# A change to a kernel

A Trainium2 kernel in Tile. Each change is traced through the code before it is run; then its result is given, and at the end why.

## The inputs

From the reference program:

~~~python
D_MODEL = 2048
BATCH = 1
SEQ = 512
DEPTH = 1
CONV_WIDTH = D_MODEL // 2
CONV_KERNEL = 31
ATTN_WIDTH = D_MODEL - CONV_WIDTH
N_HEADS = 16
HEAD_DIM = ATTN_WIDTH // N_HEADS
MIX_WIDTH = CONV_WIDTH + ATTN_WIDTH
DILATED_PATTERNS = ((128, 1), (512, 4), (2048, 16))
SPLITS = (CONV_WIDTH, CONV_WIDTH, CONV_WIDTH, ATTN_WIDTH, ATTN_WIDTH, ATTN_WIDTH, ATTN_WIDTH)
IN_WIDTH = sum(SPLITS)
SPLIT_POINTS = tuple(int(i) for i in np.cumsum(SPLITS)[:-1])
RMS_EPS = 1e-6
LN_EPS = 1e-5
MASK_VALUE = -1e30
kernel_name = "hybrid_conformer_conv_dilated_attn"
_drawn_inputs = setup_inputs
def setup_inputs(seed: int = 0) -> dict:
    key = jax.random.key(seed)
    ks = jax.random.split(key, 13)
    f32 = jnp.float32
    nrm = lambda k, shape, scale: jax.random.normal(k, shape, f32) * scale
    return {
        "x": nrm(ks[0], (BATCH, SEQ, D_MODEL), 1.0),
        "norm_g": 1.0 + nrm(ks[1], (DEPTH, D_MODEL), 0.02),
        "w_in": nrm(ks[2], (DEPTH, D_MODEL, IN_WIDTH), D_MODEL ** -0.5),
        "conv_w": nrm(ks[3], (DEPTH, CONV_KERNEL, CONV_WIDTH), CONV_KERNEL ** -0.5),
        "conv_b": nrm(ks[4], (DEPTH, CONV_WIDTH), 0.01),
        "conv_norm_g": 1.0 + nrm(ks[5], (DEPTH, CONV_WIDTH), 0.02),
        "conv_norm_b": nrm(ks[6], (DEPTH, CONV_WIDTH), 0.01),
        "conv_pw_w": nrm(ks[7], (DEPTH, CONV_WIDTH, CONV_WIDTH), CONV_WIDTH ** -0.5),
        "conv_pw_b": nrm(ks[8], (DEPTH, CONV_WIDTH), 0.01),
        "q_norm_g": 1.0 + nrm(ks[9], (DEPTH, HEAD_DIM), 0.02),
        "k_norm_g": 1.0 + nrm(ks[10], (DEPTH, HEAD_DIM), 0.02),
        "w_out": nrm(ks[11], (DEPTH, MIX_WIDTH, D_MODEL), MIX_WIDTH ** -0.5),
    }
def setup_inputs(seed=0):
    import zlib
    import numpy as np
    out = dict(_drawn_inputs(seed))
    spreads = {}
    factors = {'norm_g': 6.809,
     'conv_b': 36.335,
     'conv_norm_g': 33.959,
     'conv_norm_b': 64.0,
     'conv_pw_b': 52.396,
     'q_norm_g': 8.0,
     'k_norm_g': 8.0}
    for name, (base, spread) in spreads.items():
        noise = np.random.default_rng([zlib.crc32(name.encode()), seed]).standard_normal(out[name].shape)
        drawn = base * np.exp(spread * noise) if base else spread * noise
        out[name] = jnp.asarray(drawn.astype(out[name].dtype))
    for name, factor in factors.items():
        out[name] = (out[name] * factor).astype(out[name].dtype)
    return out
~~~

## The kernel

This version passes the check below. Parts that the changes do not touch are left out, as marked.

~~~python
import math
from contextlib import ExitStack
import numpy as np
import concourse.bass as bass
import concourse.tile as tile
from concourse import mybir
from concourse._compat import with_exitstack
F32 = mybir.dt.float32
R32 = mybir.dt.float32r
F16 = mybir.dt.float16
BF16 = mybir.dt.bfloat16
I32 = mybir.dt.int32
AF = mybir.ActivationFunctionType
OP = mybir.AluOpType
AX = mybir.AxisListType
P = 128
S = 512
D = 2048
C = 1024
KC = D // P
NT = S // P
TAPS = 31
DH = 64
RING = 8
PARTS = 4
FIRST = 2
SLOTS = 35
LP = 4
H = S // 2
WARM = 9
KU = 4
PERIOD = {0: 32, 1: 32}
PHASE = 2
START = 180
NORM_FROM = 37
PACE = 1230
RMS_EPS = 1e-6
LN_EPS = 1e-5
QK_SHIFT = 10
P_SHIFT = 14
V_SHIFT = 13
G_SHIFT = 8
TOP = 15
GROUPS = [("vg", 0), ("vg", 1), ("vg", 2), ("vg", 3), ("q", 0), ("k", 0), ("v", 0), ("bg", 0), ("q", 1), ("k", 1), ("v", 1),
          ("ag", 0), ("ag", 1), ("bg", 1), ("pw", 0), ("pw", 1)]
GROUPS += [(kind, g) for kind in ("wb", "wa") for g in range(4)]
OUT_K = {"wb": (2,), "wa": (3, 0, 1)}
SEVEN = (("vg", 3), ("q", 0), ("v", 0))
LAST_SEVEN = SEVEN[-1]
SUM_FROM = 58
SUM_STEP = 10
PACE_2 = 1480
MEASURE = 12
IN_W1 = [g for g in GROUPS if g[0] in ("vg", "q", "k", "v", "ag", "bg")]
def count_table():
    d = 384 + np.arange(P)[:, None] - np.arange(S)[None, :]
    n = np.zeros(d.shape)
    for window, step in ((128, 1), (512, 4), (2048, 16)):
        n += (d >= 0) & (d <= window) & (d % step == 0)
    return np.where(n > 0, np.log(np.maximum(n, 1.0)), -1e30).astype(np.float32)
class Weighed:
    def __init__(self, engine):
        self.engine, self.load = engine, 0.0
    def __getattr__(self, name):
        def call(out, src, *args, **kw):
            n = max(math.prod(a.shape[1:]) for a in (out, src) if hasattr(a, "shape"))
            self.load += (START if n >= H else START // 2) + n * 25 // 24
            return getattr(self.engine, name)(out, src, *args, **kw)
        return call
@with_exitstack
def layer(ctx: ExitStack, tc: tile.TileContext, xt, w1, w2, w3, g_in, conv_w, conv_b,
          ln_g, ln_b, pw_b, q_g, k_g, table, out):
    nc = tc.nc
    A, G, T = nc.scalar, nc.gpsimd, nc.tensor
    V = Weighed(nc.vector)
    pool = lambda name, bufs, **kw: ctx.enter_context(tc.tile_pool(name=name, bufs=bufs, **kw))
    PS = bass.MemoryType.PSUM
    const = pool("const", 1)
    raw_pool = pool("raw", RING)
    part_pool = pool("parts", PARTS)
    slots = pool("slots", SLOTS)
    tmp = pool("tmp", 4)
    small = pool("small", 4)
    wide = pool("wide", 8)
    att = pool("att", 4)
    lin_ps = pool("lin_ps", LP, space=PS)
    s_ps = pool("s_ps", 8 - LP, space=PS)
    ctx.enter_context(tc.manual_schedule())
    def slot(name):
        return slots.tile([P, S], F32, name=name, tag="slot")
    def wide_tile(name, shape, dt):
        return wide.tile(shape, dt, name=name, tag="wide")
    def temp(name, dt=F32, shape=None):
        return tmp.tile(shape or [P, S], dt, name=name, tag="tmp")
    def col(name, **kw):
        return small.tile([P, 1], F32, name=name, **kw)
    calendar = {}
    clock = [-1]
    def after(n, fn):
        calendar.setdefault(clock[0] + max(n, 1), []).append(fn)
    ones = const.tile([P, P], F32, name="ones")
    V.memset(ones, 1.0)
    ones16 = const.tile([P, P], BF16, name="ones16")
    V.memset(ones16, 1.0)
    gcol = const.tile([P, KC], F32, name="gcol")
    nc.scalar.dma_start(gcol, g_in)
    A.activation(small.tile([P, 1], F32, name="warm", bufs=1), ones[:, 0:1], AF.Copy)
    cw = const.tile([P, 8, TAPS], F32, name="cw")
    cb = const.tile([P, 8], F32, name="cb")
    lng = const.tile([P, 8], F32, name="lng")
    lnb = const.tile([P, 8], F32, name="lnb")
    pwb = const.tile([P, 8], F32, name="pwb")
    qg = const.tile([P, DH], F32, name="qg")
    kg = const.tile([P, DH], F32, name="kg")
    tab = const.tile([P, S], F32, name="tab")
    wz = const.tile([P, P], F16, name="wz")
    G.memset(wz, 0.0)
    wps = s_ps.tile([P, S], F32, name="ps_s")
    for _ in range(WARM):
        T.matmul(wps, wz, wz[:, None, :].to_broadcast([P, NT, P]), start=True, stop=True)
    half = const.tile([P, 1], F32, name="half")
    G.memset(half, -0.5)
    jp = temp("jp", I32, [P, P])
    G.iota(jp, pattern=[[1, P]], base=0, channel_multiplier=-1)
    ident = const.tile([P, P], F16, name="ident")
    V.tensor_scalar(ident, jp, 0.0, None, op0=OP.is_equal)
    def load_consts():
        for t, src in ((cw, conv_w), (cb, conv_b), (lng, ln_g), (lnb, ln_b), (pwb, pw_b), (tab, table)):
            nc.sync.dma_start(t, src)
        for t, src in ((qg, q_g), (kg, k_g)):
            nc.sync.dma_start(t, src.partition_broadcast(P))
    gmax = const.tile([P, 1], F32, name="gmax")
    ginv = const.tile([P, 1], F32, name="ginv")
    gp = qg
    sc = const.tile([P, 1], F32, name="sc")
    nsc = const.tile([P, 1], F32, name="nsc")
    def rsqrt(ap):
        G.tensor_tensor(ap, ap, half.to_broadcast(list(ap.shape)), op=OP.pow)
    def pow2_floor(ap):
        V.tensor_scalar(ap.bitcast(I32), ap.bitcast(I32), 0x7F800000, None, op0=OP.bitwise_and)
    def score_consts():
        V.tensor_mul(gp, qg, kg)
        V.tensor_reduce(gmax, gp, axis=AX.X, op=OP.max, apply_absolute_value=True)
        V.tensor_scalar(gmax, gmax, 1e-30, None, op0=OP.max)
        pow2_floor(gmax)
        V.reciprocal(ginv, gmax)
        V.tensor_scalar(gp, gp, ginv, None, op0=OP.mult)
        f = 2.0 ** (-2 * QK_SHIFT) * DH ** -0.5
        V.tensor_scalar(sc, gmax, f, None, op0=OP.mult)
        V.tensor_scalar(nsc, gmax, -f, None, op0=OP.mult)
        V.tensor_scalar(tab, tab, ginv, 1.0 / f, op0=OP.mult, op1=OP.mult)
    junk = const.tile([P, KU * S], mybir.dt.uint8, name="junk")
    def row_squares(src, acc, n, scale=1.0):
        with nc.allow_low_precision(reason="a bound"):
            A.activation(junk[:, :n], src, AF.Square, scale=scale, accum_out=acc)
    def bound(name, sums, done, top=TOP):
        bufs = 8 if name == "w" else 1
        scale = small.tile([P, 1], F32, name=f"{name}s", bufs=bufs)
        inv = small.tile([P, 1], F32, name=f"{name}i", bufs=bufs)
        n = sums.shape[-1]
        def sum_up():
            ps = s_ps.tile([P, S], F32, name="ps_s")
            T.matmul(ps[:, 0:n], ones16, sums, start=True, stop=True)
            V.tensor_reduce(scale, ps[:, 0:n], axis=AX.X, op=OP.add)
            G.tensor_scalar(scale, scale, 1e-30, 2.0 ** (-2 * top), op0=OP.max, op1=OP.mult)
            rsqrt(scale)
        def finish():
            pow2_floor(scale)
            V.reciprocal(inv, scale)
            done(scale, inv)
        after(2, sum_up)
        after(4, finish)
    gs = const.tile([P, KC], F32, name="gs")
    xinv = const.tile([P, 1], F32, name="xinv")
    def x_consts():
        gsq = small.tile([P, 1], BF16, name="gsq", bufs=1)
        row_squares(gcol, gsq, KC)
        def done(scale, inv):
            V.tensor_scalar(gs, gcol, scale, None, op0=OP.mult)
            V.tensor_copy(xinv, inv)
        after(2, lambda: bound("g", gsq, done, G_SHIFT))
    scales = {}
    def u_consts():
        usq = small.tile([P, 2], BF16, name="usq", bufs=1)
        row_squares(lng, usq[:, 0:1], 8, scale=33.0 * 2 ** 0.5)
        row_squares(lnb, usq[:, 1:2], 8, scale=2 ** 0.5)
        after(2, lambda: bound("u", usq, lambda s, i: scales.update(u=(s, i))))
    units = []
    for kind, g in GROUPS:
        if kind == "pw":
            units += [(w2, g, p, kind, g) for p in range(8 // KU)]
        elif kind in OUT_K:
# ... lines 193 to 201 left out
    def load(i, cuts=(0, KU)):
        if i < len(units):
            w, g, p = units[i][:3]
            raw[i] = raw_pool.tile([P, KU, S], F32, name="wf")
            for a, b in zip(cuts, cuts[1:]):
                load_part(i, a, b)
    def load_part(i, a, b):
        w, g, p = units[i][:3]
        nc.sync.dma_start(raw[i][:, a:b, :], w[g, :, p * KU + a:p * KU + b, :])
    def measure(i):
        if n_exact <= i < len(units):
# ... lines 213 to 215 left out
            if group not in sums:
                sums[group] = small.tile([P, len(mine)], BF16, name="wsum")
# ... lines 218 to 223 left out
    def exact_hi(n):
        i, k = divmod(n, KU)
        wt = parts[i, k] = part_pool.tile([P, 2, S], R32, name="wr", tag="part")
        A.activation(wt[:, 0], raw[i][:, k], AF.Copy)
    def exact_lo(n):
        i, k = divmod(n, KU)
        wt = parts[i, k]
        V.tensor_tensor(wt[:, 1], raw[i][:, k], wt[:, 0].bitcast(F32), op=OP.subtract)
        if k == KU - 1:
            raw.pop(i)
            load(i + RING)
            after(max(6, 32 - 3 * i - 5 * (8 - RING)), lambda: measure(i + RING))
    def split_hi(i):
        if i < n_plain:
            parts[i] = [part_pool.tile([P, KU, S], F16, name=n, tag="part") for n in ("wh", "wl")]
            A.activation(parts[i][0], raw[i], AF.Copy, scale=wscale[units[i][3:]][0])
    def of_next(i):
        return units[min(i + 4, len(units) - 1)][3:]
    def split_lo(i):
        if i < n_plain:
            wh, wl = parts[i]
            V.scalar_tensor_tensor(wl, raw.pop(i), wscale[units[i][3:]][0], wh, op0=OP.mult, op1=OP.subtract)
            load(i + RING)
            after(11 if of_next(i) in SEVEN else 9, lambda: measure(i + RING))
    def split16(src, scale, name):
        t = slots.tile([P, 2, S], F16, name=name, tag="slot")
        A.activation(t[:, 0, :], src, AF.Copy, scale=scale)
        after(1, lambda: V.scalar_tensor_tensor(t[:, 1, :], src, scale, t[:, 0, :], op0=OP.mult, op1=OP.subtract))
        return t[:, 0, :], t[:, 1, :]
    xr, xraw, x16 = {}, {}, {}
    xacc = slot("xacc")
    def fetch_x(k):
        xraw[k] = slot("x")
        nc.sync.dma_start(xraw[k], xt[k * P:(k + 1) * P, :])
    def split_x(k):
# ... lines 259 to 262 left out
        elif k < 8:
            t = att.tile([P, 2, S], R32, name="xr", tag="att")
            h, l = t[:, 0, :], t[:, 1, :]
        else:
            h, l = (slots.tile([P, S], R32, name=n, tag="slot") for n in ("hh", "hl"))
        g = gcol[:, k:k + 1]
        A.activation(h, x, AF.Copy, scale=g)
        V.scalar_tensor_tensor(l, x, g, h.bitcast(F32), op0=OP.mult, op1=OP.subtract)
        xr[k] = (h, l)
    def square_x(k):
        if k == 0:
            A.activation(xacc, xraw[k], AF.Square)
        else:
            t = temp("xsq")
            A.activation(t, xraw[k], AF.Square)
            V.tensor_tensor(xacc, xacc, t, op=OP.add)
    def norm_x(k):
        t = xn[k] = slot("xn")
        V.scalar_tensor_tensor(t, xraw.pop(k), gs[:, k:k + 1], rrow, op0=OP.mult, op1=OP.mult)
        n = slots.tile([P, 2, S], F16, name="x16", tag="slot")
        x16[k] = (n[:, 0, :], n[:, 1, :])
        after(1, lambda: A.activation(n[:, 0, :], t, AF.Copy))
        after(3, lambda: V.tensor_tensor(n[:, 1, :], t, n[:, 0, :], op=OP.subtract))
    xn, tx, tx_pair = {}, {}, []
    def sum_x(j):
# ... lines 288 to 291 left out
        if j % 2 == 0:
            tx_pair[:] = [p.tile([P, 2, 2, 2, H], F16, name="tx", tag=tag) for p, tag in ((wide, "wide"), (att, "att"))]
# ... lines 294 to 298 left out
        both = lambda t: t.rearrange("p (n t) -> p n t", n=2)
        def high():
            for t, s in zip(to, (t12, t34)):
                A.activation(t[:, :, 0], both(s), AF.Copy)
        def low():
            for t, s in zip(to, (t12, t34)):
                V.tensor_tensor(t[:, :, 1], both(s), t[:, :, 0], op=OP.subtract)
        after(1, high)
        after(2, low)
    rstd = const.tile([P, NT], F32, name="rstd")
    rrow = slot("rrow")
    def token_rsqrt(acc, n, eps, c, row):
        pt = s_ps.tile([P, S], F32, name="ps_s")
# ... lines 312 to 323 left out
        ps = s_ps.tile([P, S], F32, name="ps_s")
        for i, d in enumerate(diag):
            T.matmul(ps, ones.bitcast(R32), d, start=i == 0, stop=i == 1)
        A.activation(row, ps, AF.Copy)
    def tri(ps, a, b, first, last, more=False):
        (ah, al), (bh, bl) = a, b
        T.matmul(ps, ah, bh, start=first, stop=False, skip_group_check=more)
        T.matmul(ps, ah, bl, start=False, stop=False, skip_group_check=more)
        T.matmul(ps, al, bh, start=False, stop=last, skip_group_check=more)
    u, cv, bg, ag = {}, {}, {}, {}
    vs = {}
    oscale, glu, escale, agw = {}, {}, {}, {}
    def evac_scale(group):
        if group not in escale:
            other = {"pw": "u", "wa": "yab", "wb": "yb0"}.get(group[0])
            e = escale[group] = small.tile([P, 1], F32, name="esc")
            G.tensor_tensor(e, wscale[group][1], scales[other][1] if other else xinv, op=OP.mult)
        return escale[group]
# ... lines 342 to 346 left out
            def finish():
                V.tensor_mul(t, t, u.pop((i, 0)))
                u[i] = u.pop((i, 1))
# ... lines 350 to 367 left out
                V.scalar_tensor_tensor(t, ps, evac_scale(("vg", g)), glu.pop(i), op0=OP.mult, op1=OP.mult)
    def evac_gate(store, group, m, ps):
        if group == ("ag", 0):
            if m % 2 == 0:
                agw[m // 2] = wide_tile("ag2", [P, 2, S], F32)
            t = agw[m // 2][:, m % 2, :]
        else:
            t = slot("gate")
        A.activation(t, ps, AF.Silu, scale=evac_scale(group))
        store[4 * group[1] + m] = t
    by_block = lambda t: t.rearrange("p (b d) -> p b d", d=P)
    def turn_qk(to, t, src):
        nc.sync.dma_start(to[:, :, :, t * P:(t + 1) * P].rearrange("p d h t -> p (d h) t"),
                          src.rearrange("p d h t -> p (d h t)"), transpose=True)
    by_head = lambda t: t.rearrange("p (h d) -> p h d", d=DH)
    def norm_qk(store, z, sq, n, to):
        ss = small.tile([P, 8], F32, name="ss")
        got = {}
        def reduce():
            V.reduce_sum(ss, by_head(sq), axis=AX.X)
            f = 2.0 ** (-2 * QK_SHIFT)
            V.tensor_scalar(ss, ss, f / DH, f * RMS_EPS, op0=OP.mult, op1=OP.add)
            rsqrt(ss)
        def scale():
            V.tensor_mul(by_head(z), by_head(z), ss[:, :, None].to_broadcast([P, 8, DH]))
        def high():
            got["hl"] = temp("qhl", F16, [P, NT, 2, P])
            A.activation(got["hl"][:, :, 0], by_block(z), AF.Copy)
        def low():
            hl_t = got["hl"]
            V.tensor_tensor(hl_t[:, :, 1], by_block(z), hl_t[:, :, 0], op=OP.subtract)
            if store not in qk:
                qk[store] = [wide_tile("qk4", [P, 2, 2, S], F16) for _ in range(2)]
            to(qk[store], hl_t)
        for m, fn in zip(n, (reduce, scale, high, low)):
            after(m, fn)
    qk = {}
    def evac_qk(half_i, t, ps, is_k):
        r = evac_scale(("k" if is_k else "q", half_i))
        z = slot("z")
        sq = temp("sq")
        if is_k:
            V.scalar_tensor_tensor(by_head(z), by_head(ps), r, gp[:, None, :].to_broadcast([P, 8, DH]),
                                   op0=OP.mult, op1=OP.mult)
        else:
            A.activation(z, ps, AF.Copy, scale=r)
        A.activation(sq, ps, AF.Square, scale=r)
        n = [2, 6 + 4 * t, 7 + 4 * t, 9 + 4 * t]
        if is_k and ("v", half_i) in SEVEN:
            n = [4 + 5 * (t > 0), 10 + 2 * t + 2 * (t > 0), 11 + 2 * t + 2 * (t > 0), 13 + 2 * t + 2 * (t > 0)]
        norm_qk(("k" if is_k else "q", half_i), z, sq, n,
                lambda to, src: [turn_qk(to[x], t, src[:, 2 * x:2 * x + 2]) for x in range(2)])
    vscale = {}
    def begin_v(half_i):
        e = evac_scale(("v", half_i))
        osc = oscale[half_i] = small.tile([P, 1], F32, name="osc", bufs=2)
        G.tensor_scalar(osc, e, 2.0 ** (V_SHIFT - P_SHIFT), None, op0=OP.mult)
        vs[half_i] = [wide_tile("v2", [P, 2, 8, 2 * DH], F16) for _ in range(NT // 2)]
    def evac_v(half_i, t, ps):
        if t == 0:
            begin_v(half_i)
        to = vs[half_i][t // 2][:, t % 2]
        A.activation(to[:, :, :DH], by_head(ps), AF.Copy, scale=2.0 ** -V_SHIFT)
        after(2, lambda: V.scalar_tensor_tensor(to[:, :, DH:], by_head(ps), 2.0 ** -V_SHIFT, to[:, :, :DH],
                                                op0=OP.mult, op1=OP.subtract))
    u16 = {}
    def conv():
        for i0 in range(0, 8, 2):
            while i0 + 1 not in u:
                yield 1
            for i in (i0, i0 + 1):
                cv[i] = slot("cv")
                A.activation(cv[i], u[i], AF.Identity, scale=cw[:, i, TAPS - 1:TAPS], bias=cb[:, i:i + 1])
            yield 2
            for j in range(TAPS - 2, -1, -1):
                d = TAPS - 1 - j
                for i in (i0, i0 + 1):
                    V.scalar_tensor_tensor(cv[i][:, d:], u[i][:, :S - d], cw[:, i, j:j + 1], cv[i][:, d:],
                                           op0=OP.mult, op1=OP.add)
                    yield 0
            u.pop(i0), u.pop(i0 + 1)
            if i0 == 0:
                acc = slot("lnacc")
                V.tensor_add(acc, cv[0], cv[1])
            elif i0 < 6:
                for i in (i0, i0 + 1):
                    V.tensor_add(acc, acc, cv[i])
                    yield 0
        wait[1] = True
        for i in (6, 7):
            V.tensor_add(acc, acc, cv[i])
        yield 3
        while any(0 <= clock[0] - n < 8 for n in at_pair.values()):
            yield 1
        mean = s_ps.tile([P, S], F32, name="ps_s")
        T.matmul(mean, ones, acc, start=True, stop=True)
        yield 1
        mean_sb = temp("mean")
        A.activation(mean_sb, mean, AF.Copy, scale=1.0 / C)
        acc = None
# ... lines 468 to 486 left out
        c = small.tile([P, NT], F32, name="lncol")
# ... lines 488 to 503 left out
    WIDTH = [P * (i + 1) for i in range(NT)]
    FROM = [sum(WIDTH[:i]) for i in range(NT)]
    ALL = sum(WIDTH)
    def put_y(part, i, y):
        whole, n, at = ("b0", 4, i) if part == "b0" else ("ab", 12, i + 8 * (part == "b1"))
        if whole not in ysum:
            ysum[whole] = small.tile([P, n], BF16, name=f"ysum{whole}", bufs=1)
# ... lines 511 to 513 left out
            def done(s, v):
                scales["yb0"] = (s, v)
                for k in range(n):
                    after(1 + 2 * k, lambda k=k: y16.update({k + 8: split16(yf["b0"].pop(k), s, "y16")}))
# ... lines 518 to 533 left out
        def rest():
            V.tensor_add(t2, b22, t1)
            V.tensor_sub(t4, b21, t2)
# ... lines 537 to 539 left out
    def y_parts(s, v):
        scales["yab"] = (s, v)
        place = {}
        def block(name, k):
            with_ = {"b11": "t4", "b21": "t1", "t3": "t2", "t4c": "t3c", "t2c": "t1c"}.get(name)
            if name == "b22":
                if k % 2 == 0:
                    place["b22", k // 2] = slots.tile([P, 2, 2, H], F16, name="y16", tag="slot")
                t = place["b22", k // 2][:, k % 2]
            elif with_:
                place[with_, k] = slots.tile([P, 2, 2, H], F16, name="y16", tag="slot")
# ... lines 551 to 557 left out
        def plain(k):
            t = slots.tile([P, 2, S], F16, name="y16", tag="slot")
            src = yf["b1"].pop(k)
            y16[12 + k] = (t[:, 0], t[:, 1])
            for b, f in ((1, 0), (2, H)):
                if k >= 2 or b == 1:
                    tparts[f"b{k // 2 + 1}{b}c", k % 2] = (t[:, 0, f:f + H], t[:, 1, f:f + H])
            A.activation(t[:, 0], src, AF.Copy, scale=s)
            after(1, lambda: V.scalar_tensor_tensor(t[:, 1], src, s, t[:, 0], op0=OP.mult, op1=OP.subtract))
        n = 1
        for name in ("b11", None, "t4", "b21", "t1", "t3", "t2", "b22", "t4c", "t3c", "t2c", "t1c"):
            for k in range(2 if name and name[-1] == "c" else 4):
                after(n, lambda name=name, k=k: block(name, k) if name else plain(k))
                n += 1
    def gate_o(i):
        if i in ob and i in bg:
            y = bg.pop(i)
            V.scalar_tensor_tensor(y, ob.pop(i), oscale[i // 4], y, op0=OP.mult, op1=OP.mult)
            put_y(f"b{i // 4}", i % 4, y)
    def two_heads(pair):
        hf, p4 = divmod(pair, 4)
        halves = (slice(0, DH), slice(DH, P))
        st = [small.tile([P, 4 * NT], F32, name=f"st{a}") for a in range(2)]
        top, neg, total, root = ([t[:, j * NT:(j + 1) * NT] for t in st] for j in range(4))
        x = [att.tile([P, ALL], F32, name="sx", tag="att") for _ in range(2)]
        got = {}
        def scores(tiles):
            ps = {}
            for group in tiles:
                for a in range(2):
                    bank = s_ps.tile([P, S], F32, name="ps_s")
                    for n, i in enumerate(group):
                        f = sum(WIDTH[j] for j in group[:n])
                        ps[i, a] = bank[:, f:f + WIDTH[i]]
            order = [i for group in tiles for i in group]
            for i in order:
                w = WIDTH[i]
                for n, (q, k) in enumerate(((0, 0), (0, 1), (1, 0))):
                    for a, rows in enumerate(halves):
                        T.matmul(ps[i, a], qk["q", hf][p4 // 2][rows, p4 % 2, q, i * P:w],
                                 qk["k", hf][p4 // 2][rows, p4 % 2, k, :w], start=n == 0, stop=n == 2)
            for i in order:
                w = WIDTH[i]
                for a in range(2):
                    V.tensor_tensor_reduce(x[a][:, FROM[i]:FROM[i] + w], ps[i, a], tab[:, S - w:], scale=1.0, scalar=-3e38,
                                           op0=OP.add, op1=OP.max, accum_out=top[a][:, i:i + 1])
        def shift(a):
            V.tensor_scalar(neg[a], top[a], nsc, None, op0=OP.mult)
        def exps(a, i):
            xi = x[a][:, FROM[i]:FROM[i] + WIDTH[i]]
            A.activation(xi, xi, AF.Exp, scale=sc, bias=neg[a][:, i:i + 1], accum_out=total[a][:, i:i + 1])
        def roots(a):
            V.tensor_scalar(total[a], total[a], 2.0 ** -P_SHIFT, None, op0=OP.mult)
            V.reciprocal(root[a], total[a])
        def high(a, i):
            if i == 0:
                got["p", a] = att.tile([P, 2 * ALL], F16, name="hl", tag="att")
            xi = x[a][:, FROM[i]:FROM[i] + WIDTH[i]]
            hi, r = got["p", a][:, FROM[i]:FROM[i] + WIDTH[i]], root[a][:, i:i + 1]
            A.activation(hi, xi, AF.Copy, scale=r)
        def low(a, i):
            hi, lo = (got["p", a][:, f + FROM[i]:f + FROM[i] + WIDTH[i]] for f in (0, ALL))
            V.scalar_tensor_tensor(lo, x[a][:, FROM[i]:FROM[i] + WIDTH[i]], root[a][:, i:i + 1], hi,
                                   op0=OP.mult, op1=OP.subtract)
        def turn(a):
            got["t", a] = att.tile([P, 2 * ALL // P, P], F16, name="pt", tag="att")
            nc.sync.dma_start(got["t", a], got["p", a], transpose=True)
        def values():
            got["o"] = po = s_ps.tile([P, S], F32, name="ps_o", tag="ps_s")
            for i in range(NT):
                for j in range(i + 1):
                    for n, (vp, pp) in enumerate(((0, 0), (1, 0), (0, 1))):
                        for a, rows in enumerate(halves):
                            T.matmul(po[rows, i * P:(i + 1) * P],
                                     vs[hf][j // 2][:, j % 2, 2 * p4 + a, vp * DH:(vp + 1) * DH],
                                     got["t", a][:, pp * (ALL // P) + FROM[i] // P + j, :],
                                     start=j == n == 0, stop=j == i and n == 2)
        def put():
            if pair in bg:
                ob[pair] = got["o"]
            else:
                ob[pair] = slot("opair")
                A.activation(ob[pair], got["o"], AF.Copy)
            gate_o(pair)
        plan = [(0, lambda: scores(((3,),))), (3, lambda: scores(((0, 2), (1,))))]
        for a, e in ((0, 7), (1, 11)):
            h = (13, 18)[a]
            plan += [(6, lambda a=a: shift(a)), (e + 4, lambda a=a: roots(a)), (h + 6, lambda a=a: turn(a))]
            for i in range(NT):
                plan += [(e, lambda a=a, i=i: exps(a, i))]
                plan += [(h + i // 2, lambda a=a, i=i: high(a, i)), (h + 3 + i // 2, lambda a=a, i=i: low(a, i))]
        return plan, values, put
    at_pair, to_come = {}, {}
    def end_pair(pair):
        for fn in to_come.pop(pair, ()):
            fn()
    def attention(hf):
        start = max(clock[0] + 28, max(at_pair.values(), default=0) + PERIOD[0])
        start += (PHASE - start) % 8
        for p4 in range(4):
            at_pair[4 * hf + p4] = start + p4 * PERIOD[hf]
            def begin(pair=4 * hf + p4):
                end_pair(pair - 1)
                plan, values, put = two_heads(pair)
                to_come[pair] = values, put
                for n, fn in plan:
                    if n == 0:
                        fn()
                    else:
                        after(n, fn)
                after(PERIOD[hf], lambda: end_pair(pair))
            after(at_pair[4 * hf + p4] - clock[0], begin)
    def evac(group, m, ps):
        kind, g = group
        i = 4 * g + m
        if kind == "vg":
            evac_vg(g, m, ps)
        elif kind == "bg":
            evac_gate(bg, group, m, ps)
            after(1, lambda: gate_o(i))
        elif kind == "ag":
            evac_gate(ag, group, m, ps)
        elif kind in "qk":
            evac_qk(g, m, ps, kind == "k")
        elif kind == "v":
            evac_v(g, m, ps)
        elif kind == "pw":
            t = temp("ya")
            V.tensor_scalar(t, ps, evac_scale(group), pwb[:, i:i + 1], op0=OP.mult, op1=OP.add)
            y = ag.pop(i)
            def gate():
                V.tensor_mul(y, y, t)
                put_y("a", i, y)
            after(1, gate)
        elif kind == "wb":
            r = res[i // 2][:, i % 2]
            V.scalar_tensor_tensor(r, ps, evac_scale(group), r, op0=OP.mult, op1=OP.add)
    res = {}
    rows_of = lambda t, j: t[2 * j * P:2 * (j + 1) * P].rearrange("(m p) t -> p m t", p=P)
    def fetch_res(j):
        if j < 6:
            res[j] = wide_tile("res", [P, 2, S], F32)
        else:
            res[j] = att.tile([P, 2, S], F32, name="res", tag="att")
        nc.sync.dma_start(res[j], rows_of(xt, j))
    convolution = conv()
    wait = [0, False]
    def run_conv():
        pace = PACE_2 if 0 < min(at_pair.values(), default=0) <= clock[0] else PACE
        V.load = min(max(V.load - pace, -pace), 4 * pace)
        wait[0] -= 1
        while (V.load < 0 or wait[1]) and wait[0] <= 0:
            n = next(convolution, 1)
            if n:
                wait[0] = n
    banks = {}
    def exact_matmuls(n):
# ... lines 715 to 717 left out
        group = units[i][3:]
# ... lines 719 to 722 left out
        for m, a, b in terms[6 * second:][:6]:
            if k == 0 and a == b == 0:
                banks[group, m] = lin_ps.tile([P, S], F32, name="ps_l")
# ... lines 726 to 729 left out
    def slot_matmuls(i, m, half_i):
        kind, g = group = units[i][3:]
        first_u, last_u = i == of_group[group][0], i == of_group[group][-1]
        if first_u and half_i == 0:
            banks[group, m] = lin_ps.tile([P, S], F32, name="ps_l")
# ... lines 735 to 748 left out
    LENGTH = (22, 21, 21, 21)
    BEGIN = [8 * n_plain + sum(LENGTH[:g]) for g in range(5)]
    SUMS = {"s3": ("a11", "a21"), "s2": ("a21", "a22"), "s4": ("a22", "a12")}
    PLACE = {"s1": "a11", "s3": "a21", "s2": "a22", "s4": "a12"}
    wparts, plain_w, last, negative = {}, [], [], {}
    split = [set() for _ in range(4)]
    def seven_parts(g):
        if g == 4:
            return []
        of = of_group["wa", g]
        def block(name):
            b = PLACE.get(name[:2] if name[0] == "s" else "", name[:3])
            t = raw[of[0]][:, 2 * (b[2] == "2"):][:, :2] if name[-1] == "c" else raw[of[1 if b[2] == "1" else 2]]
            return t[:, :, H * (b[1] == "2"):][:, :, :H]
        def add(name):
            c = name[2:]
            if name[:2] == "s1":
                V.tensor_tensor(block("a11" + c), block("a22" + c), block("a11" + c), op=OP.subtract)
            elif c and g == 2:
                x, to = SUMS[name[:2]]
                V.tensor_tensor(block(to + c), block(to + c), block(x + c), op=OP.add)
            else:
                x, to = SUMS[name[:2]]
                nc.gpsimd.dma_start(block(to + c), block(x + c), accum_op=OP.add)
        done = split[g]
        def hi(name):
            if name[-1] == "c":
                t = slots.tile([P, 2, 2, H], F16, name="wsc", tag="slot")
            else:
                t = part_pool.tile([P, 2, KU, H], F16, name="ws", tag="part")
            wparts[g, name] = t
            A.activation(t[:, 0], block(name), AF.Copy, scale=wscale["wa", g][0])
        def lo(name):
            t = wparts[g, name]
            V.scalar_tensor_tensor(t[:, 1], block(name), wscale["wa", g][0], t[:, 0], op0=OP.mult, op1=OP.subtract)
            done.add(name)
            if done >= {"s1", "s3"} and of[1] in raw:
                free(of[1])
            if done >= {"s2", "s4"} and of[2] in raw:
                free(of[2])
            if done >= {"s1c", "s2c", "s3c", "s4c"}:
                free(of[0])
        def free(i):
            raw.pop(i)
            if i + RING < len(units):
                load(i + RING)
                after(9, lambda: measure(i + RING))
        def plain_hi():
            if not plain_w:
                plain_w.extend(att.tile([P, KU, S], F16, name=n, tag="att") for n in ("wh", "wl"))
            A.activation(plain_w[0], raw[of[0]], AF.Copy, scale=wscale["wa", g][0])
        def plain_lo():
            V.scalar_tensor_tensor(plain_w[1], raw[of[0]], wscale["wa", g][0], plain_w[0], op0=OP.mult, op1=OP.subtract)
            free(of[0])
# ... lines 803 to 809 left out
        plan = []
# ... lines 811 to 813 left out
        plan = [(n, lambda name=name, fn=fn: fn(name)) for n, name, fn in plan + adds]
        return plan if g else [(-8, plain_hi), (-6, plain_lo)] + plan
    def both_scales(g):
        if g not in negative:
            e = evac_scale(("wa", g))
            ne = small.tile([P, 1], F32, name="nesc")
            G.tensor_scalar(ne, e, -1.0, None, op0=OP.mult)
            negative[g] = e, ne
        return negative[g]
    def seven_products(g):
        e, ne = both_scales(g)
        bank = lambda pool, name: pool.tile([P, 2, H], F32, name=name, tag=name)
        ps, got = {}, {}
# ... lines 827 to 835 left out
        def spot(name, m):
            if name not in ps:
                pool, tag = (s_ps, "ps_s") if name in ("x", "z") + ("p6",) * (g > 0) else (lin_ps, "ps_l")
                ps[name] = [pool.tile([P, 2, H], F32, name=tag, tag=tag) for _ in range(3 if (g, name) == (3, "z") else 1)]
            if len(ps[name]) == 1:
                return ((ps[name][0][:, m], slice(0, H)),)
            return tuple((t[:, 0, :to - f], slice(f, to)) for t, (mt, f, to) in zip(ps[name], LAST_3) if mt == m)
# ... lines 843 to 857 left out
        def into(block, name, scale=e):
            V.scalar_tensor_tensor(r[block], ps[name][0], scale, r[block], op0=OP.mult, op1=OP.add)
        def add(block, t, op=OP.add):
            V.tensor_tensor(r[block], r[block], t, op=op)
        def store(block, m=slice(0, 2), f=0, to=H, queue=nc.sync):
            a, b = (int(c) - 1 for c in block)
            queue.dma_start(rows_of(out, 2 * g + a)[:, m, b * H + f:b * H + to], r[block][:, m, f:to])
        def alone():
            s = got["s"] = temp("p1", shape=[P, 2, H])
            A.activation(s, ps["p1"][0], AF.Copy, scale=e)
        def less(t, name, minus):
            V.scalar_tensor_tensor(t, ps[name][0], e, minus, op0=OP.mult, op1=OP.subtract)
        def both():
            q = got["s"]
            less(q, "p6", q)
            h = temp("p67", shape=[P, 2, H])
            V.scalar_tensor_tensor(h, ps["p7"][0], e, q, op0=OP.mult, op1=OP.add)
            add("12", q, OP.subtract)
            for block in ("22", "21"):
                add(block, h)
                if g == 0 or block == "21":
                    store(block)
        def end(m, f, to, queue=nc.sync):
            for t, tokens in spot("z", m):
                if tokens.start == f and tokens.stop == to:
                    o = r["12"][:, m, tokens]
                    V.scalar_tensor_tensor(o, t, e, o, op0=OP.mult, op1=OP.add)
            store("12", slice(m, m + 1), f, to, queue)
        def final():
            into("12", "z")
            store("12")
# ... lines 889 to 910 left out
    IN_SUMS = {"s1": ("a22", "a21"), "s2": ("a21", "a11"), "s4": ("a11", "a12")}
    IN_PLACE = {"s1": "a21", "s2": "a11", "s3": "a21", "s4": "a12"}
    ORDER = (("A", "a11", "b11"), ("C", "a12", "b21"), ("B", "s1", "t1"), ("A", "s2", "t2"), ("D", "a22", "t4"),
             ("A", "s3", "t3"), ("B", "s4", "b22"))
    def input_products(i0):
        kind, g = group = units[i0][3:]
        by_token = kind in ("q", "k", "v")
        weights, bank, got, done, free = {}, {}, {}, set(), set()
        e = {}
        def block(name, pair):
            b = IN_PLACE.get(name, name)
            return raw[i0 + 2 * pair + (b[2] == "2")][:, :, H * (b[1] == "2"):][:, :, :H]
        def add(name, pair):
            if name == "s3":
                V.tensor_tensor(block("a21", pair), block("a11", pair), block("a22", pair), op=OP.subtract)
            else:
                x, to = IN_SUMS[name]
                nc.gpsimd.dma_start(block(to, pair), block(x, pair), accum_op=OP.add)
        def hi(name, pair):
            t = weights[name, pair] = part_pool.tile([P, 2, KU, H], F16, name="ws", tag="part")
            A.activation(t[:, 0], block(name, pair), AF.Copy, scale=wscale[group][0])
        def lo(name, pair):
            t = weights[name, pair]
            V.scalar_tensor_tensor(t[:, 1], block(name, pair), wscale[group][0], t[:, 0], op0=OP.mult, op1=OP.subtract)
            done.add((name, pair))
            for j in range(4):
                mine = ("s4", "a22") if j % 2 else ("s2", "s3")
                if all((n, j // 2) in done for n in mine) and all(m in free for m in range(j)) and j not in free:
                    free.add(j)
                    raw.pop(i0 + j)
                    load(i0 + j + RING)
                    after(MEASURE + (0, -1, 2, 3)[j], lambda j=j: measure(i0 + j + RING))
        def x_part(name, pair, k):
            if name[0] == "t":
                n = int(name[1]) - 1
                t = tx[4 * pair + k][n // 2][:, n % 2]
                return t[:, 0], t[:, 1]
            f = H * (name[2] == "2")
            return [t[:, f:f + H] for t in x16[8 * pair + 4 * (name[1] == "2") + k]]
        def product(n, pair, m):
            to, w, x = ORDER[n]
            if to not in bank:
                bank[to] = lin_ps.tile([P, 2, H], F32, name="ps_l", tag="ps_l")
# ... lines 954 to 962 left out
        def scales_of():
            if kind == "v":
                e.update(p=2.0 ** -V_SHIFT, n=-2.0 ** -V_SHIFT)
                return
            p = evac_scale(group)
            n = small.tile([P, 1], F32, name="nesc")
            G.tensor_scalar(n, p, -1.0, None, op0=OP.mult)
            e.update(p=p, n=n)
        flat = lambda name: bank[name].rearrange("p m t -> p (m t)")
        def copy(to, name, by="p"):
            got[to] = slot("cb")
            A.activation(got[to], flat(name), AF.Copy, scale=e[by])
        def joint(to, name, other, by="p"):
            got[to] = got.pop(other)
            V.scalar_tensor_tensor(got[to], flat(name), e[by], got[to], op0=OP.mult, op1=OP.add)
            bank.pop(name)
        def fourth():
            p5 = got.pop("p5")
            got["22"] = got.pop("nw")
            V.tensor_tensor(got["22"], got["22"], p5, op=OP.subtract)
        count = [0]
        def out(name):
# ... lines 985 to 989 left out
            if kind == "vg":
                i = 2 * g + x
                A.activation(pair[:, 0], pair[:, 0], AF.Sigmoid)
                if i not in u_part:
                    u_part[i] = slot("u")
                def mul():
                    V.tensor_mul(u_part[i][:, z * H:(z + 1) * H], pair[:, 1], pair[:, 0])
                    halves[i] = halves.get(i, 0) + 1
                    if halves[i] == 2:
                        u[i] = u_part.pop(i)
                after(1, mul)
            elif kind == "v":
                if n == 0:
                    begin_v(g)
                to = vs[g][z][:, :, 4 * x:4 * x + 4]
                src = t.rearrange("p (m h d) -> p m h d", m=2, d=DH)
                A.activation(to[:, :, :, :DH], src, AF.Copy)
                after(2, lambda: V.tensor_tensor(to[:, :, :, DH:], src, to[:, :, :, :DH], op=OP.subtract))
            else:
                sq = temp("sq")
                A.activation(sq, t, AF.Square)
                if kind == "k":
                    V.tensor_mul(by_head(t), by_head(t), gp[:, None, :].to_broadcast([P, 8, DH]))
                def to(store, src):
                    for m in range(2):
                        turn_qk(store[x], 2 * z + m, src[:, 2 * m:2 * m + 2])
                norm_qk(group, t, sq, (2, 5, 6, 8), to)
        plan = [(2, scales_of), (4, lambda: copy("p1", "A")), (8, lambda: joint("11", "C", "p1")),
                (17 if kind == "v" else 9, lambda: out("11")), (12, lambda: copy("p5", "B")), (16, lambda: copy("u2", "A")),
                (20, lambda: (copy("u", "D", "n"), bank.pop("D"))), (24, lambda: copy("nw", "A", "n")), (24, lambda: joint("21", "A", "u", "n")),
                (25, fourth), (25, lambda: out("21")), (26, lambda: out("22")), (28, lambda: joint("12", "B", "u2")),
                (29, lambda: out("12"))]
# ... lines 1022 to 1031 left out
                    def matmuls(n=n, pair=pair, m=m):
                        product(n, pair, m)
                    plan.append((4 * n + 2 * pair + m, matmuls))
        return plan
    u_part, halves = {}, {}
    for i in range(4):
        raw[i] = raw_pool.tile([P, KU, S], F32, name="wf")
# ... lines 1039 to 1079 left out
    def due_now():
        return [fn for n in sorted(n for n in calendar if n <= clock[0]) for fn in calendar.pop(n)]
    for i in range(n_plain):
        kind, g = group = units[i][3:]
        if group in SEVEN:
            if i == of_group[group][0]:
                plan = ahead.pop(i) + later
                later = []
                n_next = i + 4
                if units[n_next][3:] in SEVEN:
                    ahead[n_next] = input_products(n_next)
                    plan += [(n + 28, fn) for n, fn in ahead[n_next] if n < 0]
# ... lines 1092 to 1138 left out
        for n, (m, hf) in enumerate(order):
# ... lines 1140 to 1152 left out
        plan = seven_parts(g) + [(n + LENGTH[g], fn) for n, fn in seven_parts(g + 1)] + seven_products(g)
# ... lines 1154 to 1165 left out
_INS = ["xt", "w1", "w2", "w3", "g_in", "conv_w", "conv_b", "ln_g", "ln_b", "pw_b", "q_g", "k_g", "table"]
def kernel(x, norm_g, w_in, conv_w, conv_b, conv_norm_g, conv_norm_b, conv_pw_w, conv_pw_b,
# ... lines 1168 to 1180 left out
    of = {"q": q, "k": k, "v": v, "ag": a_gate, "bg": b_gate}
    order += [of[kind][:, (lo, hi)[g]] for kind, g in IN_W1 if kind != "vg"]
    tiled = lambda ws: c(np.stack([w.reshape(-1, P, S).transpose(1, 0, 2) for w in ws]))
    halves = lambda w, n: [w[:, i * S:(i + 1) * S] for i in range(n)]
# ... lines 1185 to 1200 left out
    args = [nc.dram_tensor(f"{n}_dram", arrays[n].shape, F32, kind="ExternalInput").ap() for n in _INS]
    args.append(nc.dram_tensor("out_dram", (D, S), F32, kind="ExternalOutput").ap())
# ... lines 1203 to 1207 left out
~~~

## The check

Each version is built for the chip and then run in the instruction-level simulator with its race detector on. The run must end, and the outputs must be finite and agree with the reference within bounds. A version can fail by a data race, a semaphore race, a deadlock, NaN or inf, wrong values, a read of memory that it has not written, or a refusal by the build. The simulator fills memory that was never written with NaN and refuses most reads of bytes that still belong to an earlier tile. Tile gives a tile its slot at its first write; tiles of one tag take their slots in the order in which the code first writes them, while other ready work may be reordered; a deadlock over slots is found when the kernel is built.

## Change 1, to the kernel above

~~~diff
--- before.py
+++ after.py
@@ -24,15 +24,19 @@
 RING = 8
 PARTS = 4
 FIRST = 2
-SLOTS = 35
+SLOTS = 33
 LP = 4
 H = S // 2
 WARM = 9
 KU = 4
-PERIOD = {0: 32, 1: 32}
+PERIOD = 28
 PHASE = 2
 START = 180
 NORM_FROM = 37
+BY_SUMS = {2: 13, 4: 13, 6: 13}
+STEP = 3
+SUMS_FROM = 70
+SLOW = (("q", 0),)
 PACE = 1230
 RMS_EPS = 1e-6
 LN_EPS = 1e-5
@@ -41,11 +45,11 @@
 V_SHIFT = 13
 G_SHIFT = 8
 TOP = 15
-GROUPS = [("vg", 0), ("vg", 1), ("vg", 2), ("vg", 3), ("q", 0), ("k", 0), ("v", 0), ("bg", 0), ("q", 1), ("k", 1), ("v", 1),
+GROUPS = [("vg", 0), ("vg", 1), ("vg", 2), ("vg", 3), ("q", 0), ("k", 0), ("bg", 0), ("v", 0), ("q", 1), ("k", 1), ("v", 1),
           ("ag", 0), ("ag", 1), ("bg", 1), ("pw", 0), ("pw", 1)]
 GROUPS += [(kind, g) for kind in ("wb", "wa") for g in range(4)]
 OUT_K = {"wb": (2,), "wa": (3, 0, 1)}
-SEVEN = (("vg", 3), ("q", 0), ("v", 0))
+SEVEN = (("vg", 3), ("q", 0), ("bg", 0), ("v", 0))
 LAST_SEVEN = SEVEN[-1]
 SUM_FROM = 58
 SUM_STEP = 10
@@ -79,6 +83,8 @@
     raw_pool = pool("raw", RING)
     part_pool = pool("parts", PARTS)
     slots = pool("slots", SLOTS)
+    taps = pool("taps", 3)
+    scratch = pool("scratch", 6, space=bass.MemoryType.DRAM)
     tmp = pool("tmp", 4)
     small = pool("small", 4)
     wide = pool("wide", 8)
@@ -149,10 +155,10 @@
         V.tensor_scalar(sc, gmax, f, None, op0=OP.mult)
         V.tensor_scalar(nsc, gmax, -f, None, op0=OP.mult)
         V.tensor_scalar(tab, tab, ginv, 1.0 / f, op0=OP.mult, op1=OP.mult)
-    junk = const.tile([P, KU * S], mybir.dt.uint8, name="junk")
+    junk = const.tile([P, 1], mybir.dt.uint8, name="junk")
     def row_squares(src, acc, n, scale=1.0):
         with nc.allow_low_precision(reason="a bound"):
-            A.activation(junk[:, :n], src, AF.Square, scale=scale, accum_out=acc)
+            A.activation(junk.to_broadcast([P, n]), src, AF.Square, scale=scale, accum_out=acc)
     def bound(name, sums, done, top=TOP):
         bufs = 8 if name == "w" else 1
         scale = small.tile([P, 1], F32, name=f"{name}s", bufs=bufs)
@@ -413,7 +419,7 @@
             A.activation(z, ps, AF.Copy, scale=r)
         A.activation(sq, ps, AF.Square, scale=r)
         n = [2, 6 + 4 * t, 7 + 4 * t, 9 + 4 * t]
-        if is_k and ("v", half_i) in SEVEN:
+        if is_k and half_i == 0:
             n = [4 + 5 * (t > 0), 10 + 2 * t + 2 * (t > 0), 11 + 2 * t + 2 * (t > 0), 13 + 2 * t + 2 * (t > 0)]
         norm_qk(("k" if is_k else "q", half_i), z, sq, n,
                 lambda to, src: [turn_qk(to[x], t, src[:, 2 * x:2 * x + 2]) for x in range(2)])
@@ -431,16 +437,43 @@
         after(2, lambda: V.scalar_tensor_tensor(to[:, :, DH:], by_head(ps), 2.0 ** -V_SHIFT, to[:, :, :DH],
                                                 op0=OP.mult, op1=OP.subtract))
     u16 = {}
+    far_sums = {}
+    def tap_sums():
+        for i0, count in BY_SUMS.items():
+            while i0 + 1 not in u:
+                yield 1
+            for i in (i0, i0 + 1):
+                far_sums[i, "at"] = scratch.tile([P, S], F32, name="far")
+            for d in range(count + 1):
+                for i in (i0, i0 + 1):
+                    t = taps.tile([P, S], F32, name="tap")
+                    scale = cw[:, i, TAPS - 1 - d:TAPS - d]
+                    if d == 0:
+                        A.activation(t, u[i], AF.Identity, scale=scale, bias=cb[:, i:i + 1])
+                    else:
+                        A.activation(t[:, d:], u[i][:, :S - d], AF.Copy, scale=scale)
+                    after(1, lambda: nc.gpsimd.dma_start(far_sums[i, "at"][:, d:], t[:, d:],
+                                                         **({"accum_op": OP.add} if d else {})))
+                    yield STEP
+                    while at_group[0] in SLOW:
+                        yield 1
+            far_sums[i0] = far_sums[i0 + 1] = clock[0] + 6
     def conv():
         for i0 in range(0, 8, 2):
             while i0 + 1 not in u:
                 yield 1
+            far = BY_SUMS.get(i0, 0)
+            while far and far_sums.get(i0 + 1, 10 ** 9) > clock[0]:
+                yield 1
             for i in (i0, i0 + 1):
                 cv[i] = slot("cv")
-                A.activation(cv[i], u[i], AF.Identity, scale=cw[:, i, TAPS - 1:TAPS], bias=cb[:, i:i + 1])
-            yield 2
-            for j in range(TAPS - 2, -1, -1):
-                d = TAPS - 1 - j
+                if far:
+                    nc.sync.dma_start(cv[i], far_sums.pop((i, "at")))
+                else:
+                    A.activation(cv[i], u[i], AF.Identity, scale=cw[:, i, TAPS - 1:TAPS], bias=cb[:, i:i + 1])
+            yield 4 if far else 2
+            for d in range(1 + far, TAPS):
+                j = TAPS - 1 - d
                 for i in (i0, i0 + 1):
                     V.scalar_tensor_tensor(cv[i][:, d:], u[i][:, :S - d], cw[:, i, j:j + 1], cv[i][:, d:],
                                            op0=OP.mult, op1=OP.add)
@@ -640,22 +673,22 @@
                 A.activation(ob[pair], got["o"], AF.Copy)
             gate_o(pair)
         plan = [(0, lambda: scores(((3,),))), (3, lambda: scores(((0, 2), (1,))))]
-        for a, e in ((0, 7), (1, 11)):
-            h = (13, 18)[a]
-            plan += [(6, lambda a=a: shift(a)), (e + 4, lambda a=a: roots(a)), (h + 6, lambda a=a: turn(a))]
+        for a, e in ((0, 7), (1, 10)):
+            h = (11, 15)[a]
+            plan += [(6, lambda a=a: shift(a)), (e + 3, lambda a=a: roots(a)), (h + 5, lambda a=a: turn(a))]
             for i in range(NT):
                 plan += [(e, lambda a=a, i=i: exps(a, i))]
-                plan += [(h + i // 2, lambda a=a, i=i: high(a, i)), (h + 3 + i // 2, lambda a=a, i=i: low(a, i))]
+                plan += [(h + i // 2, lambda a=a, i=i: high(a, i)), (h + 2 + i // 2, lambda a=a, i=i: low(a, i))]
         return plan, values, put
     at_pair, to_come = {}, {}
     def end_pair(pair):
         for fn in to_come.pop(pair, ()):
             fn()
     def attention(hf):
-        start = max(clock[0] + 28, max(at_pair.values(), default=0) + PERIOD[0])
+        start = max(clock[0] + (28 if hf else 60), max(at_pair.values(), default=0) + PERIOD)
         start += (PHASE - start) % 8
         for p4 in range(4):
-            at_pair[4 * hf + p4] = start + p4 * PERIOD[hf]
+            at_pair[4 * hf + p4] = start + p4 * PERIOD
             def begin(pair=4 * hf + p4):
                 end_pair(pair - 1)
                 plan, values, put = two_heads(pair)
@@ -665,7 +698,7 @@
                         fn()
                     else:
                         after(n, fn)
-                after(PERIOD[hf], lambda: end_pair(pair))
+                after(PERIOD, lambda: end_pair(pair))
             after(at_pair[4 * hf + p4] - clock[0], begin)
     def evac(group, m, ps):
         kind, g = group
@@ -700,9 +733,12 @@
         else:
             res[j] = att.tile([P, 2, S], F32, name="res", tag="att")
         nc.sync.dma_start(res[j], rows_of(xt, j))
-    convolution = conv()
-    wait = [0, False]
+    convolution, sums_of_taps = conv(), tap_sums()
+    wait = [0, False, SUMS_FROM]
+    at_group = [None]
     def run_conv():
+        if clock[0] >= wait[2]:
+            wait[2] = clock[0] + next(sums_of_taps, 10 ** 9)
         pace = PACE_2 if 0 < min(at_pair.values(), default=0) <= clock[0] else PACE
         V.load = min(max(V.load - pace, -pace), 4 * pace)
         wait[0] -= 1
@@ -970,7 +1006,7 @@
             e.update(p=p, n=n)
         flat = lambda name: bank[name].rearrange("p m t -> p (m t)")
         def copy(to, name, by="p"):
-            got[to] = slot("cb")
+            got[to] = temp("cb") if to == "p5" and kind in ("bg", "v") else slot("cb")
             A.activation(got[to], flat(name), AF.Copy, scale=e[by])
         def joint(to, name, other, by="p"):
             got[to] = got.pop(other)
@@ -998,6 +1034,16 @@
                     if halves[i] == 2:
                         u[i] = u_part.pop(i)
                 after(1, mul)
+            elif kind == "bg":
+                for m in range(2):
+                    i = 4 * g + 2 * x + m
+                    if ("bg", i) not in u_part:
+                        u_part["bg", i] = slot("gate")
+                    A.activation(u_part["bg", i][:, z * H:(z + 1) * H], pair[:, m], AF.Silu)
+                    halves["bg", i] = halves.get(("bg", i), 0) + 1
+                    if halves["bg", i] == 2:
+                        bg[i] = u_part.pop(("bg", i))
+                        after(1, lambda i=i: gate_o(i))
             elif kind == "v":
                 if n == 0:
                     begin_v(g)
@@ -1080,7 +1126,7 @@
     def due_now():
         return [fn for n in sorted(n for n in calendar if n <= clock[0]) for fn in calendar.pop(n)]
     for i in range(n_plain):
-        kind, g = group = units[i][3:]
+        kind, g = group = at_group[0] = units[i][3:]
         if group in SEVEN:
             if i == of_group[group][0]:
                 plan = ahead.pop(i) + later
~~~

### Trace

**Step 1. The hunks, in order.**
- Constants: `SLOTS` 35→33, `PERIOD` becomes the integer 28, and `BY_SUMS`, `STEP`, `SUMS_FROM`, `SLOW` are new.
- `GROUPS`: `("bg", 0)` now precedes `("v", 0)`. `SEVEN` gains it, and `LAST_SEVEN` stays `("v", 0)`.
- Pools: `taps` (3 SBUF tiles of 2 KiB) and `scratch` (6 DRAM tiles).
- `junk` shrinks from [128, 2048] to [128, 1] uint8, written through `to_broadcast`.
- `evac_qk`: the late delays now depend on `half_i == 0`.
- `tap_sums` is new; `conv` starts pairs 2, 4, 6 from DRAM sums.
- `two_heads` plan tightened; `attention` start and period altered.
- `run_conv` drives both generators; `at_group` is written in the main loop.
- `copy`: p5 goes to `tmp` for bg and v. `out`: a bg branch.

**Step 2. Late binding in `tap_sums`.** The lambda `nc.gpsimd.dma_start(far_sums[i, "at"][:, d:], t[:, d:], ...)` captures `i`, `d`, `t` by name. Could it see later values? It is filed at clock+1. The generator then does `yield STEP`, so `wait[2] = clock[0] + 3`, and `if clock[0] >= wait[2]` resumes it two ticks after the lambda falls due. For d=0, i=2 created at 70: DMA at 71, resume at 73. For the last, d=13, i=3: DMA at c+1, resume at c+3, and only then `clock[0] + 6` is set. `yield 1` under `SLOW` comes after the DMA is out. Names are still correct, given a per-tick `due_now`; the calling lines are left out.

**Step 3. Tap arithmetic.** count=13, so d runs 0..13. d=0 uses `cw[:, i, 30:31]` with bias, d=1 uses `29:30`, d=13 uses `17:18`. `conv` continues with `range(14, 31)`, j=16..0. For pair 0, `range(1, 31)` gives j=29..0 as before. No tap is missed or doubled, and bias enters once. The first DMA has d=0, a plain write of all 512 columns; later ones accumulate on `[:, d:]`, bytes already written. `t[:, d:]` is both what is written and what is read, so stale head columns of a `tap` tile are never touched.

**Step 4. Are accumulating DMAs ordered?** The Trainium skill (the DMA page) says an accumulate reads its destination and writes it later, and that nothing holds the bytes between. Here every access goes to a `scratch` pool tile, so Tile's dependency tracking makes the overlapping writes of one tile wait on each other, and the `nc.sync.dma_start(cv[i], far_sums.pop((i, "at")))` wait on the last accumulate. In code order that load follows it: `far_sums.get(i0 + 1, 10 ** 9) > clock[0]` holds conv until six ticks after the generator's end, five after its final DMA was due at the earliest. Accumulation is issued from GpSimd, which that page requires. Six tiles are made in all (i=2..7), matching 6 buffers.

**Step 5. Life of `u`.** `tap_sums` reads `u[i]`; `conv` pops `u`. For pair 2, conv sits in the far wait until the sum is complete, so `u.pop(2)` cannot come first. The key kinds `(i, "at")` and `i` do not collide. After exhaustion `next(sums_of_taps, 10 ** 9)` stops calls.

**Step 6. `junk` with step 0.** All its writers are ACT `activation` calls on one queue, and nobody reads it. The accumulator is the useful output. The element shape [P, n] is what the old slice had. An output that repeats one byte is unusual; the Trainium skill forbids repeated destinations for DMA only and does not say so for ACTIVATE. A build check against it cannot be excluded, but no printed line shows one.

**Step 7. The bg branch.** `by_token` is false for bg, so products are feature-major like vg. Block x covers 256 channels, `pair[:, m]` is 128 of them, z a token half. Index `4*g + 2*x + m`: x=0 gives 0, 1; x=1 gives 2, 3, and each gate tile gets z=0 and z=1 before `bg[i]` exists. `scales_of` takes `evac_scale(("bg", 0))`, the true scale, before Silu; only v uses the bare power of two. The definitions of x, z, `pair` are left out, but the vg and v branches use x for channels and z for tokens in the same sense.

**Step 8. p5 in `tmp`.** It is written at plan tick 12 and last read in `fourth` at 25, out of 4 slots. Neighbours during bg are k's `sq` and `qhl`, each released by its own reduce or transposes, none of which awaits p5's reader. During v, no printed user holds the other three across ticks 12–25. No cycle is visible. p5 is [P, S] fp32, so the shape agrees with `flat`.

**Step 9. The `wide` ring with bg between k and v.** Held: four tx tiles (t1/t2), four `qk4`. v needs `v2` at `out("11")`, tick 17. t2 is the fourth product (n=3), its last matmul at 4·3+2+1=15. Bg allocates no `wide` tile, and v is still the last SEVEN group, so the old margin stands.

**Step 10. `att` in the tighter plan.** Head a=0: exps 7, roots 10, high 11–12, low 13–14, turn 16. Head a=1: exps 10, roots 13, high 15–16, low 17–18, turn 20. Each high precedes its low and each turn follows both. Slots: sx0, sx1, hl0 (11), hl1 (15) fill four. pt0 at 16 takes sx0's slot, last read at 14; pt1 at 20 takes sx1's (18) or hl0's. The next pair's sx at 28 follows `end_pair(pair - 1)`, which emits `values` first. There is no circular demand.

**Step 11. Attention start.** `clock[0] + 60` replaces 28 for the first half, room for the inserted bg group. `values` for pair 0 runs 28 ticks later still. The call site is left out. `PERIOD[...]` survives in no printed line; the three old uses are all changed.

**Step 12. Slots, 35→33.** Could v0 run out? Held then: 16 x16, eight u/cv, two more if a conv pair is in progress, one `lnacc`, four gates; cb peaks at three (u2, u, nw at tick 24, with 11 read out at 17–19 and p5 elsewhere). The worst sum is 34. It needs conv to be mid-pair at that tick; while conv waits for a far sum the total is 32. Conv's position depends on `V.load` and unseen loop lines, so the overlap is not shown. An excess by itself only waits; it deadlocks if the freeing conv op stands behind a DVE op waiting for that copy. This remains the chief risk.

**Step 13. Space.** `taps` adds 6144 bytes; two slots give back 4096 and `junk` nearly 2048 before padding. Growth is negligible.

**Step 14. Weight readiness.** Bg's units are loaded when q0's are freed, and v's when k0's are freed by `split_lo`, where `of_next` is bg, in `SEVEN`, so the measure is at 11. V starts a whole group later.

**Step 15. Weighing.** No certain fault emerged. Possible ones are a slot deadlock in v0 first, then a build objection to the step-0 output. The riskiest new access is the load of the DRAM sums, closed by `far_sums.get(i0 + 1, 10 ** 9) > clock[0]` together with Tile's tracking of the scratch tile. A pass is forecast.

Verdict before the run: it passes the check (chance of passing: 70 in 100).

### Result

The version was refused by the build.

~~~text
AssertionError: Activation output 0 (junk_130): the access pattern [[1, 128], [0, 16]] ([step, count] pairs, steps in elements) names some elements more than once. No semaphore wait can go between two writes of one instruction, and bass does not define which of them stays (an accumulating DMA loses additions). Name each element once, or split the instruction into several, each waiting for the one before to complete.
  line 1250, in kernel: layer(tc, *args)
  line 1191, in layer: fn()
  line 183, in x_consts: row_squares(gcol, gsq, KC)
  line 161, in row_squares: A.activation(junk.to_broadcast([P, n]), src, AF.Square, scale=scale, accum_out=acc)
~~~

## Trying a fix

Step 6 raised this objection but left it open. The message's pattern [[1, 128], [0, 16]] is `junk.to_broadcast([P, n])` with P = 128 and n = `KC` = 2048 // 128 = 16, reached from `row_squares(gcol, gsq, KC)`. Sixteen results per partition name one byte, because the change made `junk` [P, 1]. Both calls in `u_consts` share the fault through the same helper; no other printed instruction writes through a broadcast. The output needs one byte per element again, up to `KU * S` = 2048, as the old tile had. Restoring it alone would make the SBUF pools grow: `taps` adds 3 x 2048 = 6144 bytes, while two slots return 4096. Two tap buffers add only 4096, so the total equals the passing kernel's.

~~~diff
--- before.py
+++ after.py
@@ -84,5 +84,5 @@
     part_pool = pool("parts", PARTS)
     slots = pool("slots", SLOTS)
-    taps = pool("taps", 3)
+    taps = pool("taps", 2)
     scratch = pool("scratch", 6, space=bass.MemoryType.DRAM)
     tmp = pool("tmp", 4)
@@ -156,8 +156,8 @@
         V.tensor_scalar(nsc, gmax, -f, None, op0=OP.mult)
         V.tensor_scalar(tab, tab, ginv, 1.0 / f, op0=OP.mult, op1=OP.mult)
-    junk = const.tile([P, 1], mybir.dt.uint8, name="junk")
+    junk = const.tile([P, KU * S], mybir.dt.uint8, name="junk")
     def row_squares(src, acc, n, scale=1.0):
         with nc.allow_low_precision(reason="a bound"):
-            A.activation(junk.to_broadcast([P, n]), src, AF.Square, scale=scale, accum_out=acc)
+            A.activation(junk[:, :n], src, AF.Square, scale=scale, accum_out=acc)
     def bound(name, sums, done, top=TOP):
         bufs = 8 if name == "w" else 1
~~~

Every `junk` element is now named once, and SBUF use matches the passing kernel. With two taps, the DMA of each tap is filed one tick after its write and the generator resumes at least three ticks later, so a new tap never needs a slot whose release is not yet written. The slot count of 33, the p5 tiles in `tmp` and left-out lines could still hide a second fault, which was never reached by the refused build. Chance of passing: 70 in 100.

The patched version deadlocked.

~~~text
DeadlockException: Deadlock detected!
Tile wf_3442 (needed by I-3443, InstDMACopy from kernel.py::216) is waiting for a slot of tag 'wf' (without tag= or offset=, a tile's tag is its name) of pool 'raw' (bufs=8); all of that tag's slots are held by wf_2249, wf_2332, wf_2423, wf_2504, wf_2959, wf_3024, wf_3026, wf_3060.
Tile gate_3117 (needed by I-3118, InstActivation from kernel.py::1042) is waiting for a slot of tag 'slot' of pool 'slots' (bufs=33); all of that tag's slots are held by cb_2956, cb_3021, cb_3095, cv_1240, cv_1242, cv_3079, cv_3081, gate_2832, gate_2834, gate_3115, lnacc_3077, u_1310, u_1360, u_1518, u_1787, u_967, u_988, x16_1007, x16_1030, x16_647, x16_674, x16_709, x16_737, x16_759, x16_779, x16_802, x16_822, x16_846, x16_871, x16_895, x16_921, x16_945, x16_972.
[cut]
~~~

### A second try, on top of the first

The first fault is gone, and the slot deadlock it hid now shows. Step 12's sum of 34 occurs in bg. The 33 holders are sixteen `x16`, six `u`, four `cv`, `lnacc`, three `cb` and three gates. At tick 25 `out("21")` needs gate_3117, but its source `cb` is released only after that Silu. The waiting `wf` is likely a consequence. The fault is `SLOTS = 33`: v's tick 24 also reaches 34, and four `z` tiles beside four gates and a conv pair reach 35. Restoring 35 needs 4096 bytes. Sharing one tap buffer with `junk` supplies them. The tap's DMA must then directly follow its write, so that no tap awaits an unwritten release when `junk` asks.

~~~diff
--- before.py
+++ after.py
@@ -25,5 +25,5 @@
 PARTS = 4
 FIRST = 2
-SLOTS = 33
+SLOTS = 35
 LP = 4
 H = S // 2
@@ -84,5 +84,5 @@
     part_pool = pool("parts", PARTS)
     slots = pool("slots", SLOTS)
-    taps = pool("taps", 2)
+    taps = pool("taps", 1)
     scratch = pool("scratch", 6, space=bass.MemoryType.DRAM)
     tmp = pool("tmp", 4)
@@ -156,6 +156,6 @@
         V.tensor_scalar(nsc, gmax, -f, None, op0=OP.mult)
         V.tensor_scalar(tab, tab, ginv, 1.0 / f, op0=OP.mult, op1=OP.mult)
-    junk = const.tile([P, KU * S], mybir.dt.uint8, name="junk")
     def row_squares(src, acc, n, scale=1.0):
+        junk = taps.tile([P, KU * S], mybir.dt.uint8, name="junk", tag="tap")
         with nc.allow_low_precision(reason="a bound"):
             A.activation(junk[:, :n], src, AF.Square, scale=scale, accum_out=acc)
@@ -453,6 +453,5 @@
                     else:
                         A.activation(t[:, d:], u[i][:, :S - d], AF.Copy, scale=scale)
-                    after(1, lambda: nc.gpsimd.dma_start(far_sums[i, "at"][:, d:], t[:, d:],
-                                                         **({"accum_op": OP.add} if d else {})))
+                    nc.gpsimd.dma_start(far_sums[i, "at"][:, d:], t[:, d:], **({"accum_op": OP.add} if d else {}))
                     yield STEP
                     while at_group[0] in SLOW:
~~~

The bg peak of 34 fits in 35, and so does the later count of 35. SBUF stays level: 35 slots plus one 2048-byte buffer replace 33 slots, two taps and `junk`. Each tap's DMA and each `junk` write is traced before the next tile of the tag, so the shared buffer adds no cycle. `tmp` pressure, the raw ring and left-out lines remain the main risks. Chance of passing: 72 in 100.

The patched version passed the check.

The run confirms that the two patches together pass the check; the patched version was not run on a chip. Both faults are cured, the first one for the check. The slot saving, the one-byte `junk` and the spare taps are given up. Order is added: taps and `junk` share one buffer, and each tap's DMA follows its write directly. No run tested these hunks singly. "v's tick 24 also reaches 34" and the 35 hold only if conv is mid-pair then, which rests on left-out lines. The message proves a need for 34. Sending `nw` to `tmp` in `copy` would lower only the peaks that count `nw`, not the one with four `z` tiles, and no run tried it.

## Why change 1 failed

Two rules decide the case. The first comes from the message: an instruction's output must name each element once, because no semaphore wait can go between two writes of one instruction. The Trainium skill's DMA page gives the same reason for a DMA destination. That nobody reads `junk` does not matter to this assertion, which looks only at the pattern. Before the change the slice `junk[:, :n]` gave each result its own byte.

The second is the slot rule. A tile's first write waits for a free slot of its tag, and the build stops when the releases it needs stand behind that write. Here a Silu had to write a new gate in order to release the `cb` tile that it was reading, and the message shows that no other holder had been released either. Before the change, bg was not in `SEVEN`: `evac_gate` read PSUM, so bg held no `cb` tile of its own beside the new gates, and there were 35 slots.

On a chip. The build refuses this version, so no program exists and nothing reaches a chip.

The trace in hindsight. Step 6 reached the right line, saw "an output that repeats one byte", and let it go because "no printed line shows" a check. The observation that nobody reads `junk` answered a different question. The printed code was enough to see the pattern, and the DMA page's reason, that no wait can go between two writes of one DMA, applies equally to one ACTIVATE.

Step 12 had the right sum and the right condition, conv in the middle of a pair, but placed it in v0. It did not count bg, where the second pair of gates is created while three `cb` tiles are held. The wait also closed through the Silu that reads one of those tiles.

Step 15 was right to rank the slot deadlock as a real danger, and the second run showed it. It was wrong to place the build objection behind it, since that pattern is fixed on every schedule, and the forecast of a pass outweighed two doubts that both proved true.

Step 4 miscounts. With the last tap created at c, its DMA is due at c+1, the generator ends at c+3 and adds 6. The load in `conv` comes at c+9 at the earliest, eight ticks after that DMA was due and not five. The order it argues for still stands.

To carry over. When an instruction's output goes through a broadcast or another unusual view, write out the [step, count] pairs: a pattern that names an element more than once, such as a step of 0 with a count above 1, is refused by the builder, even if the bytes are never read. When a change also lowers a slot count, add up the held tiles at each group's peak, and treat a sum above the count as a deadlock if every release that could free a slot for the waiting write must come after it.
